# Reordering of the input stage and of the output turn/norm schedule, with a new PSUM bank assignment for the output tiles, in a hand-synchronised streaming encoder

A Trainium2 kernel in raw Bass, reviewed for correctness before it was run.

## The reference

~~~python
import jax, jax.numpy as jnp
from jax import lax
import numpy as np
D_MODEL = 1024
BATCH = 1
SEQ = 1024
DEPTH = 1
DEC_BATCH = 1
DEC_SEQ = 64
PAST_LEN = 512
CHUNK = 64
D_A = 512
D_B = 512
CONV_A = 31
CONV_B = 3
D_FF = 2816
CONV_F = 3
D_IN = 2 * D_A + 3 * D_B + 2 * D_MODEL
RMS_EPS = 1e-6
LN_EPS = 1e-5
kernel_name = "gated_parallel_conv_streaming_encoder"
def rms_norm(x, g):
    x32 = x.astype(jnp.float32)
    y = x32 * lax.rsqrt(jnp.mean(x32 * x32, axis=-1, keepdims=True) + RMS_EPS)
    return (y * g.astype(jnp.float32)).astype(x.dtype)
def layer_norm(x, g, b):
    x32 = x.astype(jnp.float32)
    mu = jnp.mean(x32, axis=-1, keepdims=True)
    xc = x32 - mu
    var = jnp.mean(xc * xc, axis=-1, keepdims=True)
    y = xc * lax.rsqrt(var + LN_EPS) * g.astype(jnp.float32) + b.astype(jnp.float32)
    return y.astype(x.dtype)
def causal_dwconv(h, prev, w):
    width, ch = w.shape
    hp = jnp.concatenate([prev.astype(h.dtype), h], axis=1)
    y = lax.conv_general_dilated(
        hp, w[:, None, :].astype(h.dtype), window_strides=(1,), padding="VALID",
        dimension_numbers=("NWC", "WIO", "NWC"), feature_group_count=ch)
    return y, hp[:, hp.shape[1] - (width - 1):, :]
def layer(x, st_a, st_b, st_f, norm1_g, w_in, b_gate, dw_a, b_dw_a, ln_a_g, ln_a_b, w_a_out,
          dw_b, w_b_out, w_o, norm2_g, w_up, dw_f, w_down):
    h = rms_norm(x, norm1_g)
    z = h @ w_in
    a_val, a_gate, b_g, c_g, b_val, gates = jnp.split(
        z, [D_A, 2 * D_A, 2 * D_A + D_B, 2 * D_A + 2 * D_B, 2 * D_A + 3 * D_B], axis=-1)
    u = a_val * jax.nn.sigmoid(a_gate)
    u, new_a = causal_dwconv(u, st_a, dw_a)
    u = jax.nn.silu(layer_norm(u + b_dw_a, ln_a_g, ln_a_b))
    y_a = u @ w_a_out
    v, new_b = causal_dwconv(c_g * b_val, st_b, dw_b)
    y_b = (b_g * v) @ w_b_out
    g = jax.nn.sigmoid(gates + b_gate)
    g_a, g_b = jnp.split(g, 2, axis=-1)
    x = x + (g_a * y_a + g_b * y_b) @ w_o
    h = rms_norm(x, norm2_g)
    f_gate, f_val = jnp.split(h @ w_up, 2, axis=-1)
    f_gate, new_f = causal_dwconv(f_gate, st_f, dw_f)
    x = x + (jax.nn.silu(f_gate) * f_val) @ w_down
    return x, new_a, new_b, new_f
def setup_inputs(seed: int = 0) -> dict:
    key = jax.random.key(seed)
    ks = jax.random.split(key, 24)
    f32 = jnp.float32
    nrm = lambda k, shape, s: jax.random.normal(k, shape, f32) * s
    return {
        "x_prompt": nrm(ks[0], (BATCH, SEQ, D_MODEL), 1.0),
        "x_sample": nrm(ks[1], (DEC_BATCH, DEC_SEQ, D_MODEL), 1.0),
        "cache_conv_a": nrm(ks[2], (DEPTH, DEC_BATCH, CONV_A - 1, D_A), 0.5),
        "cache_conv_b": nrm(ks[3], (DEPTH, DEC_BATCH, CONV_B - 1, D_B), 0.5),
        "cache_ffn_conv": nrm(ks[4], (DEPTH, DEC_BATCH, CONV_F - 1, D_FF), 0.5),
        "norm1_g": 1.0 + nrm(ks[5], (DEPTH, D_MODEL), 0.02),
        "w_in": nrm(ks[6], (DEPTH, D_MODEL, D_IN), D_MODEL ** -0.5),
        "b_gate": nrm(ks[7], (DEPTH, 2 * D_MODEL), 0.02),
        "dw_a": nrm(ks[8], (DEPTH, CONV_A, D_A), CONV_A ** -0.5),
        "b_dw_a": nrm(ks[9], (DEPTH, D_A), 0.02),
        "ln_a_g": 1.0 + nrm(ks[10], (DEPTH, D_A), 0.02),
        "ln_a_b": nrm(ks[11], (DEPTH, D_A), 0.02),
        "w_a_out": nrm(ks[12], (DEPTH, D_A, D_MODEL), D_A ** -0.5),
        "dw_b": nrm(ks[13], (DEPTH, CONV_B, D_B), CONV_B ** -0.5),
        "w_b_out": nrm(ks[14], (DEPTH, D_B, D_MODEL), D_B ** -0.5),
        "w_o": nrm(ks[15], (DEPTH, D_MODEL, D_MODEL), D_MODEL ** -0.5),
        "norm2_g": 1.0 + nrm(ks[16], (DEPTH, D_MODEL), 0.02),
        "w_up": nrm(ks[17], (DEPTH, D_MODEL, 2 * D_FF), D_MODEL ** -0.5),
        "dw_f": nrm(ks[18], (DEPTH, CONV_F, D_FF), CONV_F ** -0.5),
        "w_down": nrm(ks[19], (DEPTH, D_FF, D_MODEL), D_FF ** -0.5),
        "final_g": 1.0 + nrm(ks[20], (D_MODEL,), 0.02),
    }
def reference(x_prompt, x_sample, cache_conv_a, cache_conv_b, cache_ffn_conv, norm1_g, w_in, b_gate,
              dw_a, b_dw_a, ln_a_g, ln_a_b, w_a_out, dw_b, w_b_out, w_o, norm2_g, w_up, dw_f,
              w_down, final_g):
    n_p = x_prompt.shape[0]
    dt = x_prompt.dtype
    zero_a = jnp.zeros((n_p, CONV_A - 1, D_A), dt)
    zero_b = jnp.zeros((n_p, CONV_B - 1, D_B), dt)
    zero_f = jnp.zeros((n_p, CONV_F - 1, D_FF), dt)
    xp, xs = x_prompt, x_sample
    pa, pb, pf, sa, sb, sf = [], [], [], [], [], []
    for l in range(DEPTH):
        w_l = (norm1_g[l], w_in[l], b_gate[l], dw_a[l], b_dw_a[l], ln_a_g[l], ln_a_b[l], w_a_out[l],
               dw_b[l], w_b_out[l], w_o[l], norm2_g[l], w_up[l], dw_f[l], w_down[l])
        xp, na, nb, nf = layer(xp, zero_a, zero_b, zero_f, *w_l)
        pa.append(na); pb.append(nb); pf.append(nf)
        xs, na, nb, nf = layer(xs, cache_conv_a[l], cache_conv_b[l], cache_ffn_conv[l], *w_l)
        sa.append(na); sb.append(nb); sf.append(nf)
    y_prompt = rms_norm(xp, final_g)
    y_sample = rms_norm(xs, final_g)
    return (y_prompt, y_sample, jnp.stack(pa), jnp.stack(pb), jnp.stack(pf),
            jnp.stack(sa), jnp.stack(sb), jnp.stack(sf))
_drawn_inputs = setup_inputs
def setup_inputs(seed=0):
    import zlib
    import numpy as np
    out = dict(_drawn_inputs(seed))
    spreads = {}
    factors = {'b_gate': 8.0,
     'b_dw_a': 4.783,
     'ln_a_g': 7.39,
     'ln_a_b': 8.0,
     'norm2_g': 2.858,
     'final_g': 8.677,
     'cache_conv_b': 3.299}
    for name, (base, spread) in spreads.items():
        noise = np.random.default_rng([zlib.crc32(name.encode()), seed]).standard_normal(out[name].shape)
        drawn = base * np.exp(spread * noise) if base else spread * noise
        out[name] = __import__('jax').numpy.asarray(drawn.astype(out[name].dtype))
    for name, factor in factors.items():
        out[name] = (out[name] * factor).astype(out[name].dtype)
    return out
~~~

## The kernel before

This version passed the check below.

Parts that the change does not touch are left out, as marked.

~~~python
from contextlib import ExitStack
import concourse.bass as bass
from concourse import mybir
F32 = mybir.dt.float32
F32R = mybir.dt.float32r
ALU = mybir.AluOpType
ACT = mybir.ActivationFunctionType
P = 128
CHUNKS = 3
def streaming_encoder(nc: bass.Bass, ins, outs):
    D = ins["x_prompt"].shape[2]
    NP = ins["x_prompt"].shape[1]
    NS = ins["x_sample"].shape[1]
    TAPS_A, DA = ins["dw_a"].shape[1:]
    TAPS_B, DB = ins["dw_b"].shape[1:]
    TAPS_F, DF = ins["dw_f"].shape[1:]
    RMS_EPS, LN_EPS = 1e-6, 1e-5
    KD, KA, KB, KF = D // P, DA // P, DB // P, DF // P
    HA, H = TAPS_A - 1, TAPS_B - 1
    assert TAPS_F == TAPS_B == 3 and KA == KB == 4 and KD == 8 and KF % 2 == 0
    P0 = H
    S0 = 2 * H + NP
    W = S0 + NS
    CW = W // CHUNKS
    assert CW * CHUNKS == W and CW % 2 == 0 and CW <= 512
    UW = 2 * HA + NP + NS
    CVW = UW - HA
    US = 2 * HA + NP
    CS = HA + NP
    TILES = [(0, r, P, P0 + r) for r in range(0, NP, P)] + [(1, 0, NS, S0)]
    NT = len(TILES)
    SW = NT * P
    T3 = NT // CHUNKS
    CUTS = [0] + [P0 + T3 * P * c for c in range(1, CHUNKS)] + [W]
    CUT_LEN = [b - a for a, b in zip(CUTS, CUTS[1:])]
    assert T3 * CHUNKS == NT and 256 <= min(CUT_LEN) and max(CUT_LEN) <= 512
    N_A = 0
    N_B = N_A + 2 * KA
    N_P1 = N_B + 3 * KB
    N_P2 = N_P1 + 2 * KD
    N_WO = N_P2 + 2 * KD
    N_F = N_WO + KD
    G = KF // 2
    X_A, Y_A = 0, NT // 2
    X_B, Y_B = X_A + KA, Y_A + KA
    X_P1, Y_P1 = X_B + 3 * KB // 2, Y_B + 3 * KB // 2
    X_P2, Y_P2 = X_P1 + KD, Y_P1 + KD
    X_WO, Y_WO = X_P2 + KD, Y_P2 + KD
    X_F0, Y_F0 = X_WO + KD // 2, Y_WO + KD // 2
    X_F1, Y_F1 = X_F0 + 2, Y_F0 + 2
    X_DL = X_F1 + 6 * (G - 1)
    S_COLS = (NT + 1) // 2
    S_MEAN = S_COLS + 1
    S_VAR = S_MEAN + 2
    S_LNR = S_VAR + 1
    S_XT = S_LNR + 2
    S_STATE = S_XT + NT
    S_MS = S_STATE + 1
    S_R2 = S_MS + 1
    S_FST = S_R2 + 2
    S_END = S_FST + 1
    SKIP = (NT + 1) // 2
    Q_F = KB + 2 * KA
    PACKS = [
# ... lines 65 to 76 left out
    NC = n
    pack_at = [C[p[0][0]] for p in PACKS]
    at = [-(-nc.sbuf_base // 64) * 64]
    def place(name, shape, dtype, offset=None):
        size = 4
        for s in shape[1:]:
# ... lines 83 to 106 left out
    U_AT = KD * W - KA * UW
    u_in = mid[:, U_AT:].rearrange("p (c n) -> p c n", c=KA)
    merged = mid[:, :].rearrange("p (c n) -> p c n", c=KD)
    XHAT = 4
# ... lines 111 to 119 left out
    EA = KA * CVW
    EB = EA + CVW
    EC = EB + SW
# ... lines 123 to 135 left out
    ST_B = 2 * HA * KA
    ST_F = ST_B + 2 * H * KB
    def every(ap, first, count, step, k):
        return ap[:, first:first + count * step].rearrange("p (r c) -> p r c", c=step)[:, :, bass.ds(k, 1)]
    def col(name, k):
        return cols[:, bass.ds(C[name] + k, 1)]
    with ExitStack() as ctx:
        X = ctx.enter_context(nc.psum_tensor("X", [P, CHUNKS, 512], F32))
        Y = ctx.enter_context(nc.psum_tensor("Y", [P, CHUNKS, 512], F32))
        S = ctx.enter_context(nc.psum_tensor("S", [P, 2, 512], F32))
        S_flat = S[:, :, :].rearrange("p b n -> p (b n)")
        def sem(name):
            return ctx.enter_context(nc.semaphore(name))
# ... lines 149 to 153 left out
        stored = sem("stored")
        x_out, y_out, s_out = sem("x_out"), sem("y_out"), sem("s_out")
        unit_done, down_done, s_full, xt_done = sem("unit_done"), sem("down_done"), sem("s_full"), sem("xt_done")
        whi_done, wlo_done = sem("whi_done"), sem("wlo_done")
        wdhi_done, wdlo_done = sem("wdhi_done"), sem("wdlo_done")
        hhi_done, hlo_done = sem("hhi_done"), sem("hlo_done")
        qhi_done, qlo_done = sem("qhi_done"), sem("qlo_done")
        const_done, mean_done, rs_done, pads_done = sem("const_done"), sem("mean_done"), sem("rs_done"), sem("pads_done")
        warm = sem("warm")
        ss_done, sq_done, silu_done, state_done = sem("ss_done"), sem("sq_done"), sem("silu_done"), sem("state_done")
        xhat_done, hist_done, u_part, tap_done = sem("xhat_done"), sem("hist_done"), sem("u_part"), sem("tap_done")
        b_step, ln_step, prod_done, stat_step = sem("b_step"), sem("ln_step"), sem("prod_done"), sem("stat_step")
        f_step, y_done = sem("f_step"), sem("y_done")
        wo_part, added_part = sem("wo_part"), sem("added_part")
        value_part, ac_part, qhi_part, qlo_part = sem("value_part"), sem("ac_part"), sem("qhi_part"), sem("qlo_part")
        last_added = sem("last_added")
        def last_wo(c):
            return (wo_part, c + 1) if c < CHUNKS - 1 else (unit_done, N_F)
        def last_wo_added(c):
            return (added_part, c + 1) if c < CHUNKS - 1 else (y_out, Y_F0)
        LAST_BANKS = 4
        TURN_AT, NORM_AFTER = (1, 3, 5), (4, 6, 7)
        def rows3(ap):
            return ap.rearrange("p (c n) -> p c n", c=CHUNKS)
        def bank(b):
            return b[:, :, 0:CW]
        B_STEPS = 5
        F_STEPS = 6
        def input_banks(t, rows):
            b = Y[:, 1:3, :] if t % 2 else S[:, :, :]
            return b.rearrange("p b (k n) -> p (b k) n", n=P)[:, :, 0:rows]
        def output_banks(t):
            b = X[:, 0:2, :] if t == NT - 1 else Y[:, 1:3, :] if t % 2 else S[:, :, :]
            return b[0:TILES[t][2], :, :].rearrange("p b n -> p (b n)")
        w_in_cols = ins["w_in"].rearrange("l (k p) c -> p (l k) c", p=P)
        w_a_cols = ins["w_a_out"].rearrange("l (k p) c -> p (l k) c", p=P)
        w_b_cols = ins["w_b_out"].rearrange("l (k p) c -> p (l k) c", p=P)
        w_o_cols = ins["w_o"].rearrange("l (k p) c -> p (l k) c", p=P)
        w_up_cols = ins["w_up"].rearrange("l (k p) c -> p (l k) c", p=P)
        w_down_rows = ins["w_down"].rearrange("l (g k p) c -> (l g) p k c", p=P, k=2)
        x_rows = [ins["x_prompt"].rearrange("b s d -> (b s) d"), ins["x_sample"].rearrange("b s d -> (b s) d")]
        y_rows = [outs["y_prompt"].rearrange("b s d -> (b s) d"), outs["y_sample"].rearrange("b s d -> (b s) d")]
        AG, AV = DA, 0
        BG, BC, BV = 2 * DA, 2 * DA + DB, 2 * DA + 2 * DB
        GA = 2 * DA + 3 * DB
        GB = GA + D
        block = ctx.enter_context(nc.Block())
        @block.sync
        def _(sp):
            def x_load(t):
                g, r, rows, _ = TILES[t]
                if t >= 3:
                    sp.wait_ge(xhat_done, t - 2)
                    sp.wait_ge(ss_done, t - 2)
                sp.dma_start(x_slot[t % 3][0:rows, :], x_rows[g][r:r + rows, :]).then_inc(x_in[t % 3], 16)
            def load(src, c, n0, per=0, i=0, first=False):
                s, k = n0 % 2, src.shape[1]
                if not first:
                    n = n0 + per * i
                    sp.wait_ge(wlo_done, n - 1)
# ... lines 214 to 218 left out
            x_load(2)
            load(w_in_cols, AG, 0, first=True)
            x_load(3)
            load(w_in_cols, AV, 1, first=True)
# ... lines 223 to 259 left out
            n_out = 0
            sp.wait_ge(s_out, S_STATE + 1)
            for s, group in enumerate(("p", "s")):
                sp.dma_start(outs[f"new_conv_a_{group}"].rearrange("l b r (c p) -> (l b r c) p", p=P),
                             state_rows[0:HA * KA, s, :]).then_inc(stored, 16)
                sp.dma_start(outs[f"new_conv_b_{group}"].rearrange("l b r (c p) -> (l b r c) p", p=P),
                             state_rows[s * H * KB:(s + 1) * H * KB, 2, :]).then_inc(stored, 16)
            sp.wait_ge(s_out, S_FST + 1)
            for s, group in enumerate(("p", "s")):
                sp.dma_start(outs[f"new_ffn_conv_{group}"].rearrange("l b r (c p) -> (l b r c) p", p=P),
                             state_rows[s * H * KF:(s + 1) * H * KF, 3, :]).then_inc(stored, 16)
            for t, (g, r, rows, _) in enumerate(TILES):
                sp.wait_ge(y_done, t + 1)
                sp.dma_start(y_rows[g][r:r + rows, :], out_rows[0:rows, t, :]).then_inc(stored, 16)
            sp.wait_ge(stored, 16 * (6 + NT))
        @block.gpsimd
        def _(pool):
# ... lines 277 to 298 left out
            pool.memset(e_b[:, CVW:SW], 0.0).then_inc(pads_done, 1)
            pool.wait_ge(s_out, S_VAR + 1)
            pool.tensor_tensor(r9, m9, half, ALU.pow).then_inc(rs_done, 1)
            pool.wait_ge(qlo_done, KB + 2 * KA)
# ... lines 303 to 305 left out
            pool.memset(sq2, 0.0).then_inc(stat_step, 1)
            pool.wait_ge(s_out, S_MS + 1)
            pool.tensor_tensor(r9, m9, half, ALU.pow).then_inc(rs_done, 1)
            for t, (_, _, rows, _) in enumerate(TILES):
# ... lines 310 to 316 left out
        def _(pe):
            def products(dst, w_at, a, cols, k, first, last):
                hi, lo = a
                for p, (w, act) in enumerate(((w_at[0], hi), (w_at[0], lo), (w_at[1], hi))):
                    done = pe.matmul(dst, w, act[:, k, cols[0]:cols[1]], start=(first and p == 0), stop=(last and p == 2))
                return done
            def unit_weights(slot, k):
                return w_hi[:, slot, k * P:(k + 1) * P], w_lo[:, slot, k * P:(k + 1) * P]
            def chunk(b, c, slot, k_tiles, hi, lo, before=None, cuts=None):
                cols = (c * CW, c * CW + CW) if cuts is None else (cuts[c], cuts[c + 1])
                for k in range(k_tiles):
# ... lines 328 to 331 left out
                return last
            def unit(n0, per, i, free, uses, k_tiles, hi, lo, hooks=(), before=None, part=None, cuts=None):
                slot = n0 % 2
                b = (X, Y)[slot]
# ... lines 336 to 345 left out
            def turn_params():
                pe.wait_ge(params_in, 16 * sum(len(p) for p in PACKS))
                pe.wait_ge(s_out, S_COLS)
                for k, rows in enumerate(pack_rows):
                    last = pe.transpose(S[:, 0, pack_at[k]:pack_at[k] + rows], packs[0:rows, k, :],
                                        ident[0:rows, 0:rows])
                last.then_inc(s_full, 1)
            def turn_input(t):
# ... lines 354 to 358 left out
                for k in range(KD):
                    last = pe.transpose(b[:, first_bank + k // 4, (k % 4) * P:(k % 4) * P + rows],
                                        mid[0:rows, (t % XHAT) * D + k * P:(t % XHAT) * D + (k + 1) * P],
                                        ident[0:rows, 0:rows])
                last.then_inc(xt_done, 1)
            def turned(t):
                pe.wait_ge(s_out, 1 + t // 2)
                if t:
                    pe.wait_ge(y_out, (t + 1) // 2)
# ... lines 368 to 408 left out
            def mean_row(part):
                def run():
                    if part == 0:
                        pe.wait_ge(ln_step, 3)
                        pe.wait_ge(pads_done, 1)
                    pe.wait_ge(s_out, S_MEAN + part)
                    row_of(e_b, part)()
                return run
# ... lines 417 to 420 left out
            def ln_columns():
                pe.wait_ge(ln_step, 10)
                pe.wait_ge(s_out, S_VAR)
                sum_columns(e_b)
            def ln_row(part):
                def run():
                    if part == 0:
                        pe.wait_ge(ln_step, 11)
                    pe.wait_ge(s_out, S_LNR + part)
                    row_of(diag, part)()
                return run
# ... lines 432 to 441 left out
            def turn_residual(t, use, loads, s):
                rows = TILES[t][2] if isinstance(t, int) else P
                pe.wait_ge(xr_in[s], 16 * loads)
                pe.wait_ge(s_out, use)
                for k in range(KD):
                    last = pe.transpose(S[:, k // 4, (k % 4) * P:(k % 4) * P + rows],
# ... lines 448 to 455 left out
            for k in range(KD):
                pe.wait_ge(hlo_done, k + 1)
                for c in range(CHUNKS):
                    last = products(X[:, c, 0:CW], unit_weights(0, k), (h_hi, h_lo), (c * CW, c * CW + CW), k,
                                    k == 0, k == KD - 1)
            last.then_inc(unit_done, 1)
            turn_residual(NT - 1, S_XT + NT - 1, KD // 2 + 1, 0)
            unit(N_WO + 1, 2, 0, y_out, Y_WO, KD, h_hi, h_lo)
            with pe.Fori(1, KD // 2 - 1) as i:
                unit(N_WO, 2, i, x_out, X_WO + i, KD, h_hi, h_lo)
                unit(N_WO + 1, 2, i, y_out, Y_WO + i, KD, h_hi, h_lo)
            i = KD // 2 - 1
            unit(N_WO, 2, i, x_out, X_WO + i, KD, h_hi, h_lo)
            unit(N_WO + 1, 2, i, y_out, Y_WO + i, KD, h_hi, h_lo, part=wo_part)
            pe.wait_ge(state_done, 2)
            pe.wait_ge(b_step, B_STEPS * KB)
            pe.wait_ge(s_out, S_STATE)
            for s in range(2):
                pe.transpose(S[0:HA * KA, 0, s * P:(s + 1) * P], state[:, s * HA * KA:(s + 1) * HA * KA], ident[:, :])
            pe.transpose(S[0:2 * H * KB, 0, 2 * P:3 * P], state[:, ST_B:ST_F], ident[:, :]).then_inc(s_full, 1)
            def ffn_in(c):
                return lambda k: pe.wait_ge(hlo_done, KD + KD * c + k + 1)
            def rms_columns():
                pe.wait_ge(stat_step, 1 + KD)
                pe.wait_ge(s_out, S_MS)
                sum_columns(sq2)
            def rms_row(part):
                def run():
                    if part == 0:
                        pe.wait_ge(stat_step, KD + 2)
                    pe.wait_ge(s_out, S_R2 + part)
                    row_of(diag, part)()
                return run
            unit(N_F, 0, 0, x_out, X_F0, KD, h_hi, h_lo, (None, None, rms_columns), before=ffn_in)
            unit(N_F + 1, 0, 0, y_out, Y_F0, KD, h_hi, h_lo, (None, rms_row(0), rms_row(1)))
            unit(N_F + 2, 0, 0, x_out, X_F0 + 1, KD, h_hi, h_lo)
            unit(N_F + 3, 0, 0, y_out, Y_F0 + 1, KD, h_hi, h_lo)
            def down_weights(k, m):
                return wd_hi[:, k, m * P:(m + 1) * P], wd_lo[:, k, m * P:(m + 1) * P]
            def down(group, x_use, y_use):
                pe.wait_ge(wdlo_done, group + 1)
                pe.wait_ge(qlo_done, KB + 2 * KA + 2 * group + 2)
                for m in range(KD):
                    b, free, uses = ((Y, y_out, y_use), (X, x_out, x_use))[m % 2]
                    pe.wait_ge(free, uses + m // 2)
                    for c in range(CHUNKS):
                        for k in range(2):
                            last = products(b[:, c, 0:CW], down_weights(k, m), (q_hi, q_lo), (c * CW, c * CW + CW), k,
                                            k == 0, k == 1)
                    last.then_inc(down_done, 1)
            def ffn_units(i, **value_unit):
                xb, yb = X_F1 - 6 + 6 * i, Y_F1 - 6 + 6 * i
                unit(N_F, 4, i, x_out, xb, KD, h_hi, h_lo)
                down(i - 1, xb + 1, yb)
                unit(N_F + 1, 4, i, y_out, yb + 4, KD, h_hi, h_lo)
                unit(N_F + 2, 4, i, x_out, xb + 5, KD, h_hi, h_lo)
                unit(N_F + 3, 4, i, y_out, yb + 5, KD, h_hi, h_lo, **value_unit)
            with pe.Fori(1, G - 1) as i:
                ffn_units(i)
            ffn_units(G - 1, part=value_part, cuts=CUTS)
            pe.wait_ge(f_step, F_STEPS * (KF - 1) + 2)
            pe.wait_ge(s_out, S_FST)
            pe.transpose(S[0:2 * H * KF, 0, 0:P], state[:, ST_F:], ident[:, :]).then_inc(s_full, 1)
            def turn_output(t):
                _, _, rows, c0 = TILES[t]
                if t == NT - 1:
                    b, first_bank = X, 0
                else:
                    b, first_bank = ((S, 0), (Y, 1))[t % 2]
                    if t == 0:
                        pe.wait_ge(s_out, S_END)
                    if t >= 2:
                        pe.wait_ge(y_done, t - 1)
                for k in range(KD):
                    pe.wait_ge(last_added, (t // T3) * KD + k + 1)
                    last = pe.transpose(b[0:rows, first_bank + k // 4, (k % 4) * P:(k % 4 + 1) * P],
                                        stream[:, k, c0:c0 + rows], ident[:, :])
                last.then_inc(xt_done, 1)
            pe.wait_ge(wdlo_done, G)
            pe.wait_ge(qlo_done, Q_F + 2 * G - 1)
            for c in range(CHUNKS):
                pe.wait_ge(qlo_part, c + 1)
                for m in range(KD):
                    if c and m in TURN_AT:
                        turn_output((c - 1) * T3 + TURN_AT.index(m))
                    j = c * KD + m
                    if j >= LAST_BANKS:
                        pe.wait_ge(last_added, j - LAST_BANKS + 1)
                    elif j < CHUNKS:
                        pe.wait_ge(x_out, X_DL)
                    for k in range(2):
                        last = products((X, Y)[j % LAST_BANKS // CHUNKS][:, j % LAST_BANKS % CHUNKS, 0:CUT_LEN[c]],
                                        down_weights(k, m), (q_hi, q_lo), (CUTS[c], CUTS[c + 1]), k, k == 0, k == 1)
                    last.then_inc(down_done, 1)
            for t in range(NT - T3, NT):
                turn_output(t)
        @block.scalar
        def _(act):
            act.wait_ge(const_done, 3)
            act.activation(state_rows[:, 0, 0:NT], half, ACT.Square).then_inc(warm, 1)
            def split_hi(n0, per=0, i=0, k_tiles=KD, first=False):
                s = n0 % 2
                act.wait_ge(w_in[s], 16 * (n0 // 2 + 1) + 16 * (per // 2) * i)
                if not first:
                    act.wait_ge(unit_done, n0 - 1 + per * i)
                act.activation(w_hi[:, s, 0:k_tiles * P], w_raw[:, s, 0:k_tiles * P], ACT.Copy).then_inc(whi_done, 1)
            def square_rows(t):
                rows = TILES[t][2]
                act.wait_ge(x_in[t % 3], 16 * (t // 3 + 1))
                if t:
                    act.wait_ge(ss_done, t)
                act.activation(t1[0:rows, 0:D], x_slot[t % 3][0:rows, :], ACT.Square,
                               accum_out=ss[0:rows, t:t + 1]).then_inc(ss_done, 1)
            square_rows(0)
            square_rows(1)
            split_hi(0, first=True)
            for t, (_, _, rows, c0) in enumerate(TILES):
                if t + 2 < NT:
                    square_rows(t + 2)
                act.wait_ge(xt_done, t + 1)
                act.activation(h_hi[:, :, c0:c0 + rows], input_banks(t, rows), ACT.Copy).then_inc(hhi_done, 1)
                if t == 2:
                    split_hi(1, first=True)
            act.wait_ge(s_full, 1)
            act.activation(cols[:, :], S[:, 0, 0:NC], ACT.Copy).then_inc(s_out, 1)
            def sigmoid(b, dst, bias, n, out):
                act.wait_ge(unit_done, n + 1)
                act.activation(rows3(dst), bank(b), ACT.Sigmoid, bias=bias).then_inc(out, 1)
            with act.Fori(0, KA) as j:
                split_hi(N_A + 2, 2, j)
                act.wait_ge(y_out, Y_A + j)
                sigmoid(X, t0[:, :], 0.0, N_A + 2 * j, x_out)
                split_hi(N_A + 3, 2, j)
            act.wait_ge(y_out, Y_A + KA)
            for s, c0 in enumerate((HA + NP - HA, UW - HA)):
                act.activation(state[:, s * HA * KA:(s + 1) * HA * KA].rearrange("p (r c) -> p c r", c=KA),
                               u_in[:, :, c0:c0 + HA], ACT.Copy).then_inc(state_done, 1)
            with act.Fori(0, KB // 2) as b:
                for u in range(2):
                    bk, out = ((X, x_out), (Y, y_out))[u]
                    nb = N_B + 3 * u
                    split_hi(nb + 2, 6, b)
                    act.wait_ge(*((x_out, X_B + 3 * b), (y_out, Y_B + 3 * b + 1))[u])
                    act.wait_ge(unit_done, nb + 1 + 6 * b)
                    act.activation(rows3(t0[:, :]), bank(bk), ACT.Copy).then_inc(out, 1)
                    split_hi(nb + 3, 6, b)
                    split_hi(nb + 4, 6, b, k_tiles=KD)
                    use = (X_B + 3 * b + 2, Y_B + 3 * b + 3)[u]
                    act.wait_ge((x_out, y_out)[u], use)
                    act.activation(q_hi[:, bass.ds(2 * b + u, 1), H:W], t1[:, H:W].rearrange("p (a n) -> p a n", a=1),
                                   ACT.Copy).then_inc(qhi_done, 1)
            def mix_gates(n0, gate, i, temps_free):
                for u in range(2):
                    split_hi(n0 + 2 + u, 4, i, k_tiles=KB)
                    temps_free(u)
                    sigmoid((X, Y)[u], (t0, t1)[u][:, :], col("b_gate", gate + u + 2 * i), n0 + u + 4 * i,
# ... lines 612 to 625 left out
            def copy_row(dst, n, part, scale=1.0, width=CVW):
                act.wait_ge(s_full, n + 1 + part - SKIP)
                lo, hi = (0, 1024) if part == 0 else (1024, width)
                act.activation(dst[:, lo:hi], S_flat[:, 0:hi - lo], ACT.Copy, scale=scale).then_inc(s_out, 1)
            b_free(i)(0)
            split_hi(N_P1 + 2, 4, i, k_tiles=KB)
# ... lines 632 to 651 left out
            for c in range(KA):
                act.wait_ge(silu_done, c + 1)
                for a, b, n in ((0, P0, NP), (CS, S0, NS)):
                    act.activation(q_hi[:, c, b:b + n], cv[:, c, a:a + n], ACT.Copy).then_inc(qhi_done, 1)
            def a_free(i):
                def run(u):
# ... lines 658 to 660 left out
            def load_x(t, s, turned_before):
                act.wait_ge(s_full, turned_before)
                act.dma_start(xr[:, s * D:(s + 1) * D], x_rows[0][bass.ds(t * P, P), :]).then_inc(xr_in[s], 16)
            def residual(t, c0, rows, use):
                act.wait_ge(s_full, use + 1 - SKIP)
                act.wait_ge(qlo_done, KB + 2 * KA)
                act.activation(stream[:, :, bass.ds(c0, rows)],
                               S[:, :, :].rearrange("p b (k n) -> p (b k) n", n=P)[:, :, 0:rows],
                               ACT.Copy).then_inc(s_out, 1)
            def merged_hi(k):
                act.wait_ge(prod_done, k + 1)
                act.activation(h_hi[:, k, :], merged[:, k, :], ACT.Copy).then_inc(hhi_done, 1)
            def merge_pair(i, last=False):
                load_x(2 * i, 0, S_XT - SKIP + 2 * i)
# ... lines 675 to 699 left out
            for c in range(CHUNKS):
                act.wait_ge(*last_wo(c))
                for k in range(KD):
                    if k == KD - 1:
                        act.wait_ge(*last_wo_added(c))
                    act.activation(h_hi[:, k, c * CW:(c + 1) * CW], stream[:, k, c * CW:(c + 1) * CW], ACT.Copy,
                                   scale=col("norm2_g", k)).then_inc(hhi_done, 1)
            split_hi(N_WO + 3, 2, KD // 2 - 1)
            square_stream(KD // 2 - 1, 1)
            act.wait_ge(s_full, S_STATE + 1 - SKIP)
            act.activation(state_rows[0:HA * KA, 0:2, :].rearrange("p a n -> p (a n)"), S[0:HA * KA, 0, 0:2 * P],
                           ACT.Copy).then_inc(state_done, 1)
            act.activation(state_rows[0:2 * H * KB, 2, :], S[0:2 * H * KB, 0, 2 * P:3 * P], ACT.Copy).then_inc(s_out, 1)
            def silu(f):
                act.wait_ge(f_step, F_STEPS * f + 5)
                act.activation(sl, t1[:, :], ACT.Silu).then_inc(silu_done, 1)
            def ffn_hi(f, u, out, use):
                act.wait_ge(out, use)
                act.activation(q_hi[:, u, :], ac, ACT.Copy).then_inc(qhi_done, 1)
            def split_down(g):
                act.wait_ge(wd_in, 16 * g + 16)
                act.wait_ge(down_done, KD * g)
                act.activation(wd_hi[:, :, :].rearrange("p k c -> p (k c)"), wd_raw, ACT.Copy).then_inc(wdhi_done, 1)
            split_hi(N_F + 2)
            copy_row(rb2, S_R2, 0, 1.0, W)
# ... lines 725 to 745 left out
            yb = Y_F1 - 6 + 6 * i
            split_hi(N_F + 2, 4, i)
            silu(2 * i)
            split_hi(N_F + 3, 4, i)
            split_down(i)
            ffn_hi(2 * i, 0, y_out, yb + 5)
            silu(2 * i + 1)
            for c in range(CHUNKS):
                act.wait_ge(ac_part, c + 1)
                act.activation(q_hi[:, 1, CUTS[c]:CUTS[c + 1]], ac[:, CUTS[c]:CUTS[c + 1]], ACT.Copy).then_inc(qhi_part, 1)
            act.wait_ge(s_full, S_FST + 1 - SKIP)
            act.activation(state_rows[0:2 * H * KF, 3, :], S[0:2 * H * KF, 0, 0:P], ACT.Copy).then_inc(s_out, 1)
            for t, (_, _, rows, _) in enumerate(TILES):
                act.wait_ge(xt_done, NT + t + 1)
                act.wait_ge(ss_done, NT + t)
                act.activation(t0[0:rows, 0:D], output_banks(t), ACT.Square,
                               accum_out=ss[0:rows, t:t + 1]).then_inc(ss_done, 1)
        @block.vector
        def _(dve):
            def sub(out, full, hi, done):
                dve.tensor_tensor(out, full, hi.bitcast(F32), ALU.subtract).then_inc(done, 1)
            def split_lo(n0, per=0, i=0, k_tiles=KD):
                s, n = n0 % 2, k_tiles * P
                dve.wait_ge(whi_done, n0 + 1 + per * i)
                sub(w_lo[:, s, 0:n], w_raw[:, s, 0:n], w_hi[:, s, 0:n], wlo_done)
            def normalise(t):
                rows = TILES[t][2]
                dve.wait_ge(rs_done, t + 1)
                if t >= XHAT:
                    dve.wait_ge(xt_done, t - XHAT + 1)
                dve.scalar_tensor_tensor(mid[0:rows, (t % XHAT) * D:(t % XHAT + 1) * D], x_slot[t % 3][0:rows, :],
                                         rs[0:rows, t:t + 1], g1_row[0:rows, :], ALU.mult,
                                         ALU.mult).then_inc(xhat_done, 1)
            dve.wait_ge(g1_in, 16)
            normalise(0)
            normalise(1)
            split_lo(0)
            for t, (_, _, rows, c0) in enumerate(TILES):
                if t + 2 < NT:
                    normalise(t + 2)
                dve.wait_ge(hhi_done, t + 1)
                sub(h_lo[:, :, c0:c0 + rows], input_banks(t, rows), h_hi[:, :, c0:c0 + rows], y_out if t % 2 else s_out)
                if t == 2:
                    split_lo(1)
            dve.wait_ge(const_done, 11)
            dve.wait_ge(s_out, S_COLS + 1)
            dve.tensor_copy(u_in[:, :, US - HA:US],
                            cols[:, C["cache_conv_a"]:C["cache_conv_a"] + HA * KA].rearrange("p (r c) -> p c r", c=KA)
                            ).then_inc(hist_done, 1)
            dve.memset(res[:, EB:EB + H], 0.0).then_inc(hist_done, 1)
            def first_tap(c):
                dve.wait_ge(hist_done, 2)
                dve.tensor_scalar(res[:, bass.ds(c * CVW, CVW)], mid[:, bass.ds(U_AT + c * UW, CVW)],
                                  col("dw_a", c), col("b_dw_a", c), ALU.mult, ALU.add).then_inc(tap_done, 1)
            def tap(c, k):
                dve.wait_ge(tap_done, c * TAPS_A + k)
                dst = res[:, bass.ds(c * CVW, CVW)]
                dve.scalar_tensor_tensor(dst, mid[:, bass.ds(U_AT + c * UW + k, CVW)], col("dw_a", k * KA + c), dst,
                                         ALU.mult, ALU.add).then_inc(tap_done, 1)
            def glu(j):
                dve.wait_ge(x_out, X_A + j + 1)
                dve.wait_ge(unit_done, N_A + 2 * j + 2)
# ... lines 808 to 831 left out
            def mixer_b(b, u, taps):
# ... lines 833 to 851 left out
                out = v_row[:, H:W]
                dve.tensor_scalar(out, bw_in[:, 0:W - H], col("dw_b", c), None, ALU.mult).then_inc(b_step, 1)
                for k in range(1, TAPS_B):
                    dve.wait_ge(b_step, step + 2 + k)
# ... lines 856 to 897 left out
            split_lo(N_P1 + 2, 4, i, k_tiles=KB)
            dve.wait_ge(s_out, S_MEAN + 2)
            for c in range(KA):
                dve.tensor_tensor(cv[:, c, :], cv[:, c, :], e_c[:, 0:CVW], ALU.subtract).then_inc(ln_step, 1)
# ... lines 902 to 908 left out
            def moments(use, n, eps):
                dve.wait_ge(s_full, use + 1 - SKIP)
                dve.tensor_scalar(m9, S[:, 0, 0:NT], 1.0 / n, eps, ALU.mult, ALU.add).then_inc(s_out, 1)
            def diagonals(done, count):
                dve.wait_ge(rs_done, count)
# ... lines 914 to 922 left out
            merge_b(1, i, N_P1 + 3 + 4 * i)
            dve.wait_ge(s_out, S_LNR + 2)
            for c in range(KA):
                dve.tensor_tensor(cv[:, c, :], cv[:, c, :], e_c[:, 0:CVW], ALU.mult).then_inc(ln_step, 1)
# ... lines 927 to 939 left out
            def merged_lo(k):
                dve.wait_ge(hhi_done, NT + k + 1)
                sub(h_lo[:, k, :], merged[:, k, :], h_hi[:, k, :], hlo_done)
            with dve.Fori(0, KD // 2 - 1) as i:
# ... lines 944 to 957 left out
            merged_lo(KD - 1)
            dve.wait_ge(s_out, S_XT + NT)
            dve.wait_ge(pads_done, 3)
            def add_residual(i, u):
# ... lines 962 to 979 left out
            for c in range(CHUNKS):
# ... lines 981 to 984 left out
                for k in range(KD):
                    dve.wait_ge(hhi_done, NT + KD + c * KD + k + 1)
                    dve.scalar_tensor_tensor(h_lo[:, k, part], stream[:, k, part], col("norm2_g", k),
                                             h_hi[:, k, part].bitcast(F32), ALU.mult, ALU.subtract).then_inc(hlo_done, 1)
# ... lines 989 to 1002 left out
            def conv(f, k):
                out = t1[:, H:W]
                dve.wait_ge(f_step, F_STEPS * f + (1 if k == 0 else 2 + k))
                if k == 0:
                    dve.tensor_scalar(out, t0[:, 0:W - H], col("dw_f", f), None, ALU.mult).then_inc(f_step, 1)
                else:
                    dve.scalar_tensor_tensor(out, t0[:, k:k + W - H], col("dw_f", k * KF + f), out,
# ... lines 1010 to 1029 left out
            split_lo(N_F + 2)
            dve.wait_ge(s_out, S_R2 + 2)
            gate(0, N_F, X_F0)
            for k in range(TAPS_F):
# ... lines 1034 to 1073 left out
            with dve.Fori(1, G - 1) as i:
                ffn_group(i)
            ffn_group(G - 1, last=True)
            dve.wait_ge(f_step, F_STEPS * KF)
            for c in range(CHUNKS):
                part = slice(CUTS[c], CUTS[c + 1])
                dve.wait_ge(*((value_part, c + 1) if c < CHUNKS - 1 else (unit_done, N_F + 4 * G)))
                dve.tensor_tensor(ac[:, part], Y[:, c, 0:CUT_LEN[c]], sl[:, part], ALU.mult).then_inc(ac_part, 1)
                dve.wait_ge(qhi_part, c + 1)
                sub(q_lo[:, 1, part], ac[:, part], q_hi[:, 1, part], qlo_part)
            def final_norm(t):
                rows = TILES[t][2]
                dve.wait_ge(rs_done, NT + 2 + t + 1)
                dve.scalar_tensor_tensor(out_rows[0:rows, t, :], output_banks(t), rs[0:rows, t:t + 1],
                                         gf_row[0:rows, :], ALU.mult, ALU.mult).then_inc(y_done, 1)
            dve.wait_ge(gf_in, 16)
            for c in range(CHUNKS):
                part = slice(CUTS[c], CUTS[c + 1])
                for m in range(KD):
                    j = c * KD + m
                    dve.wait_ge(down_done, KD * (G - 1) + j + 1)
                    dve.tensor_tensor(stream[:, m, part],
                                      (X, Y)[j % LAST_BANKS // CHUNKS][:, j % LAST_BANKS % CHUNKS, 0:CUT_LEN[c]],
                                      stream[:, m, part], ALU.add).then_inc(last_added, 1)
                    if c and m in NORM_AFTER:
                        final_norm((c - 1) * T3 + NORM_AFTER.index(m))
            for t in range(NT - T3, NT):
                final_norm(t)
_INS = ["x_prompt", "x_sample", "cache_conv_a", "cache_conv_b", "cache_ffn_conv", "norm1_g", "w_in", "b_gate",
        "dw_a", "b_dw_a", "ln_a_g", "ln_a_b", "w_a_out", "dw_b", "w_b_out", "w_o", "norm2_g", "w_up", "dw_f",
        "w_down", "final_g"]
_OUTS = ["y_prompt", "y_sample", "new_conv_a_p", "new_conv_b_p", "new_ffn_conv_p",
         "new_conv_a_s", "new_conv_b_s", "new_ffn_conv_s"]
def kernel(**inputs):
    import concourse.bacc as bacc
    import numpy as np
    from concourse.bass_utils import run_bass_kernel_spmd
    nc = bacc.Bacc("TRN2", target_bir_lowering=False, num_devices=1, dynamic_dma_scratch_size=1024)
    arrays = {f"in_{n}": np.ascontiguousarray(inputs[n]) for n in _INS}
    shapes = {
        "y_prompt": inputs["x_prompt"].shape,
        "y_sample": inputs["x_sample"].shape,
    }
    for name in ("conv_a", "conv_b", "ffn_conv"):
# ... lines 1118 to 1120 left out
    ins = {n: nc.dram_tensor(f"in_{n}", arrays[f"in_{n}"].shape, F32, kind="ExternalInput").ap() for n in _INS}
    outs = {n: nc.dram_tensor(f"out_{n}", shapes[n], F32, kind="ExternalOutput").ap() for n in _OUTS}
    streaming_encoder(nc, ins, outs)
    got = run_bass_kernel_spmd(nc, [arrays], core_ids=[0])
    return tuple(got.results[0][f"out_{n}"] for n in _OUTS)
~~~

## The change

The change tightens the two ends of the kernel. At the start, ScalarE and VectorE handle the first turned input tiles before splitting the first weights, so TensorE gets its activations sooner. At the end, output transposes and final norms are spread over the last down-projection at listed (chunk, m) points. A table, `OUT_BANKS`, gives the three tail tiles X, S and Y in turn, so that the first tail tile need not wait for an earlier tile's norm. The broadcast of the second RMS scale also moves one chunk earlier.

~~~diff
--- before.py
+++ after.py
@@ -171,21 +171,23 @@
             return (wo_part, c + 1) if c < CHUNKS - 1 else (unit_done, N_F)
         def last_wo_added(c):
             return (added_part, c + 1) if c < CHUNKS - 1 else (y_out, Y_F0)
         LAST_BANKS = 4
-        TURN_AT, NORM_AFTER = (1, 3, 5), (4, 6, 7)
+        TURN_BEFORE = [(c, m) for c in range(1, CHUNKS) for m in (1, 3, 6)]
+        NORM_AFTER = [(1, 4), (1, 7), (2, 1), (2, 4), (2, 6), (2, 7)]
         def rows3(ap):
             return ap.rearrange("p (c n) -> p c n", c=CHUNKS)
         def bank(b):
             return b[:, :, 0:CW]
         B_STEPS = 5
         F_STEPS = 6
+        OUT_BANKS = [((S, 0), (Y, 1))[t % 2] for t in range(NT - T3)] + [(X, 0), (S, 0), (Y, 1)]
         def input_banks(t, rows):
             b = Y[:, 1:3, :] if t % 2 else S[:, :, :]
             return b.rearrange("p b (k n) -> p (b k) n", n=P)[:, :, 0:rows]
         def output_banks(t):
-            b = X[:, 0:2, :] if t == NT - 1 else Y[:, 1:3, :] if t % 2 else S[:, :, :]
-            return b[0:TILES[t][2], :, :].rearrange("p b n -> p (b n)")
+            b, first_bank = OUT_BANKS[t]
+            return b[0:TILES[t][2], first_bank:first_bank + 2, :].rearrange("p b n -> p (b n)")
         w_in_cols = ins["w_in"].rearrange("l (k p) c -> p (l k) c", p=P)
         w_a_cols = ins["w_a_out"].rearrange("l (k p) c -> p (l k) c", p=P)
         w_b_cols = ins["w_b_out"].rearrange("l (k p) c -> p (l k) c", p=P)
         w_o_cols = ins["w_o"].rearrange("l (k p) c -> p (l k) c", p=P)
@@ -486,9 +488,9 @@
                     pe.wait_ge(s_out, S_R2 + part)
                     row_of(diag, part)()
                 return run
             unit(N_F, 0, 0, x_out, X_F0, KD, h_hi, h_lo, (None, None, rms_columns), before=ffn_in)
-            unit(N_F + 1, 0, 0, y_out, Y_F0, KD, h_hi, h_lo, (None, rms_row(0), rms_row(1)))
+            unit(N_F + 1, 0, 0, y_out, Y_F0, KD, h_hi, h_lo, (rms_row(0), rms_row(1)))
             unit(N_F + 2, 0, 0, x_out, X_F0 + 1, KD, h_hi, h_lo)
             unit(N_F + 3, 0, 0, y_out, Y_F0 + 1, KD, h_hi, h_lo)
             def down_weights(k, m):
                 return wd_hi[:, k, m * P:(m + 1) * P], wd_lo[:, k, m * P:(m + 1) * P]
@@ -517,16 +519,14 @@
             pe.wait_ge(s_out, S_FST)
             pe.transpose(S[0:2 * H * KF, 0, 0:P], state[:, ST_F:], ident[:, :]).then_inc(s_full, 1)
             def turn_output(t):
                 _, _, rows, c0 = TILES[t]
-                if t == NT - 1:
-                    b, first_bank = X, 0
-                else:
-                    b, first_bank = ((S, 0), (Y, 1))[t % 2]
-                    if t == 0:
-                        pe.wait_ge(s_out, S_END)
-                    if t >= 2:
-                        pe.wait_ge(y_done, t - 1)
+                b, first_bank = OUT_BANKS[t]
+                if t == 0:
+                    pe.wait_ge(s_out, S_END)
+                used = [u for u in range(t) if OUT_BANKS[u] == OUT_BANKS[t]]
+                if used:
+                    pe.wait_ge(y_done, used[-1] + 1)
                 for k in range(KD):
                     pe.wait_ge(last_added, (t // T3) * KD + k + 1)
                     last = pe.transpose(b[0:rows, first_bank + k // 4, (k % 4) * P:(k % 4 + 1) * P],
                                         stream[:, k, c0:c0 + rows], ident[:, :])
@@ -535,10 +535,10 @@
             pe.wait_ge(qlo_done, Q_F + 2 * G - 1)
             for c in range(CHUNKS):
                 pe.wait_ge(qlo_part, c + 1)
                 for m in range(KD):
-                    if c and m in TURN_AT:
-                        turn_output((c - 1) * T3 + TURN_AT.index(m))
+                    if (c, m) in TURN_BEFORE:
+                        turn_output(TURN_BEFORE.index((c, m)))
                     j = c * KD + m
                     if j >= LAST_BANKS:
                         pe.wait_ge(last_added, j - LAST_BANKS + 1)
                     elif j < CHUNKS:
@@ -565,18 +565,28 @@
                 if t:
                     act.wait_ge(ss_done, t)
                 act.activation(t1[0:rows, 0:D], x_slot[t % 3][0:rows, :], ACT.Square,
                                accum_out=ss[0:rows, t:t + 1]).then_inc(ss_done, 1)
+            def input_hi(t):
+                _, _, rows, c0 = TILES[t]
+                act.wait_ge(xt_done, t + 1)
+                act.activation(h_hi[:, :, c0:c0 + rows], input_banks(t, rows), ACT.Copy).then_inc(hhi_done, 1)
             square_rows(0)
             square_rows(1)
+            input_hi(0)
+            square_rows(2)
             split_hi(0, first=True)
-            for t, (_, _, rows, c0) in enumerate(TILES):
+            input_hi(1)
+            square_rows(3)
+            input_hi(2)
+            square_rows(4)
+            split_hi(1, first=True)
+            square_rows(5)
+            input_hi(3)
+            for t in range(4, NT):
                 if t + 2 < NT:
                     square_rows(t + 2)
-                act.wait_ge(xt_done, t + 1)
-                act.activation(h_hi[:, :, c0:c0 + rows], input_banks(t, rows), ACT.Copy).then_inc(hhi_done, 1)
-                if t == 2:
-                    split_hi(1, first=True)
+                input_hi(t)
             act.wait_ge(s_full, 1)
             act.activation(cols[:, :], S[:, 0, 0:NC], ACT.Copy).then_inc(s_out, 1)
             def sigmoid(b, dst, bias, n, out):
                 act.wait_ge(unit_done, n + 1)
@@ -775,19 +785,27 @@
                     dve.wait_ge(xt_done, t - XHAT + 1)
                 dve.scalar_tensor_tensor(mid[0:rows, (t % XHAT) * D:(t % XHAT + 1) * D], x_slot[t % 3][0:rows, :],
                                          rs[0:rows, t:t + 1], g1_row[0:rows, :], ALU.mult,
                                          ALU.mult).then_inc(xhat_done, 1)
+            def input_lo(t):
+                _, _, rows, c0 = TILES[t]
+                dve.wait_ge(hhi_done, t + 1)
+                sub(h_lo[:, :, c0:c0 + rows], input_banks(t, rows), h_hi[:, :, c0:c0 + rows], y_out if t % 2 else s_out)
             dve.wait_ge(g1_in, 16)
             normalise(0)
             normalise(1)
+            input_lo(0)
+            normalise(2)
+            input_lo(1)
             split_lo(0)
-            for t, (_, _, rows, c0) in enumerate(TILES):
+            input_lo(2)
+            normalise(3)
+            normalise(4)
+            split_lo(1)
+            for t in range(3, NT):
+                input_lo(t)
                 if t + 2 < NT:
                     normalise(t + 2)
-                dve.wait_ge(hhi_done, t + 1)
-                sub(h_lo[:, :, c0:c0 + rows], input_banks(t, rows), h_hi[:, :, c0:c0 + rows], y_out if t % 2 else s_out)
-                if t == 2:
-                    split_lo(1)
             dve.wait_ge(const_done, 11)
             dve.wait_ge(s_out, S_COLS + 1)
             dve.tensor_copy(u_in[:, :, US - HA:US],
                             cols[:, C["cache_conv_a"]:C["cache_conv_a"] + HA * KA].rearrange("p (r c) -> p c r", c=KA)
@@ -1094,10 +1112,10 @@
                     dve.wait_ge(down_done, KD * (G - 1) + j + 1)
                     dve.tensor_tensor(stream[:, m, part],
                                       (X, Y)[j % LAST_BANKS // CHUNKS][:, j % LAST_BANKS % CHUNKS, 0:CUT_LEN[c]],
                                       stream[:, m, part], ALU.add).then_inc(last_added, 1)
-                    if c and m in NORM_AFTER:
-                        final_norm((c - 1) * T3 + NORM_AFTER.index(m))
+                    if (c, m) in NORM_AFTER:
+                        final_norm(NORM_AFTER.index((c, m)))
             for t in range(NT - T3, NT):
                 final_norm(t)
 _INS = ["x_prompt", "x_sample", "cache_conv_a", "cache_conv_b", "cache_ffn_conv", "norm1_g", "w_in", "b_gate",
         "dw_a", "b_dw_a", "ln_a_g", "ln_a_b", "w_a_out", "dw_b", "w_b_out", "w_o", "norm2_g", "w_up", "dw_f",
~~~

## The check

The check is the build for the chip, then a run in the instruction-level simulator with its race detector on. The run must end, and the outputs must be finite and agree with the reference within bounds. The ways it can end:

A. it passes
B. a data race: two accesses to the same memory (SBUF, PSUM or DRAM) that nothing orders, a PSUM bank conflict among them
C. a semaphore race: a wait that different increments can meet, or an increment or clear that is not ordered with a wait and can change what the wait sees
D. deadlock or hang: instructions wait on each other for ever, whether the build finds the cycle, the simulator stops, or the run times out
E. NaN or inf turns up in an output or on the way
F. wrong values: finite, but they differ from the reference by more than the check allows
G. a read of memory that was never written or still holds another tile's data, or an access out of bounds
H. the build refuses the kernel: no space, an operand or instruction that the hardware rules do not allow, or a check of the builder such as low-precision accumulation
I. the chip stops the program with an error

## The review, before the run

Sizes: NT = 9, T3 = 3, KD = 8, CUTS = [0, 386, 770, 1092], CUT_LEN = 386, 384, 322. The last down-projection has j = 0..23, and j % 4 selects X0, X1, X2 or Y0.

**Output banks, the riskiest area.** `OUT_BANKS` gives t = 0..5 alternately S and Y[1:3], then t = 6 X[0:2], t = 7 S, t = 8 Y[1:3].
- Reuse of S and Y is covered by `pe.wait_ge(y_done, used[-1] + 1)`. The waits are t2≥1, t3≥2, t4≥3, t5≥4, t7≥5 and t8≥6, each naming the previous user's norm.
- For t = 6 `used` is empty, because no earlier output tile had X. X0 and X1 were, however, just used by the down-projection: j = 20 in X0 and j = 21 in X1. VectorE reads them in the `stream` adds, which raise `last_added` to 21 and 22.
- The only waits in `turn_output(6)` are `pe.wait_ge(last_added, (t // T3) * KD + k + 1)`, which is 17 + k.
- k = 0..3 write X0 and wait for 17..20. The add of j = 20 is covered only indirectly: `turn_output(5)`, before j = 22, waits for `y_done` ≥ 4, and `final_norm(3)` follows that add on VectorE.
- k = 4 writes X[0:128, 1, 0:128] after `last_added` ≥ 21. That proves only that j = 20 was added. The add of j = 21 reads X[:, 1, 0:322] and brings the count to 22.
- Nothing earlier on TensorE covers this. j = 22 waits for 19, j = 23 for 20, and `y_done` ≥ 4 precedes the add of j = 21 in VectorE's order.
- The transpose write and the VectorE read of X1 are therefore unordered and overlap in bytes, in one bank and the same quadrants. Per the PSUM page of the Trainium skill, a TensorE write and a VectorE read on one bank and quadrant must be kept apart by a semaphore.
- The old version used X only for t = 8. By then `turn_output(6)` and `turn_output(7)` had waited for `last_added` ≥ 24, so X needed no wait of its own. Moving X to t = 6 drops that cover.
- In time, VectorE probably finishes j = 21 during the transposes of tile 5 and the products of j = 22 and 23, so values would likely be right. A detector that goes by required semaphore counts still sees the pair as unordered.

**Deadlock at the tail.** Norms run after j = 12, 15, 17, 20, 22 and 23; turns run before j = 9, 11, 14, 17, 19 and 22. Each turn waits for a norm whose add belongs to a product already issued. Each norm's tile was turned earlier. No cycle.

**ScalarE and pool chain.** `xt_done`, `ss_done` and `rs_done` still count tiles in order 0..8. `output_banks` follows the same table as `turn_output`, so readers and writer agree on banks.

**Input stage.**
- `input_hi` and `input_lo` still run in order 0..8, so `hhi_done`, `s_out` and `y_out` keep their meaning.
- `whi_done` and `wlo_done` still count split 0, then split 1.
- `square_rows(5)` needs `x_load(5)`, hence `xhat_done` ≥ 3. `normalise(2)` gives that after `input_lo(0)`, and `input_hi(0)` is early on ScalarE.
- `normalise(3)` now follows `input_lo(2)`, which needs only turn 2. `normalise(4)` waits for `xt_done` ≥ 1.
- `split_lo(0)` now follows `input_lo(1)`. This would hang only if TensorE needed weights before turning tile 1; chunk 0 spans 364 columns and needs tiles 0 to 2 anyway.

**RMS hook.** `(rms_row(0), rms_row(1))` keeps the waits on `stat_step` and `s_out`. `rms_row(1)` needs only part 0's `copy_row`, which follows `split_hi(N_F + 2)` and so needs only unit N_F. The tuple is shorter than CHUNKS; the empty default suggests short tuples are handled, but that body is not shown.

**Numerics, shapes, uninitialised reads.** Arithmetic is unchanged. Tile 8 has 64 rows and both sides slice to 64.

Least trust: tile 6's transposes into X at k = 4, against the VectorE add of j = 21.

Chances: A 13%, B 77%, C 2%, D 3%, E 0.5%, F 2%, G 0.5%, H 1.5%, I 0.5%.

Forecast: B

## The result

The version failed with a data race.

~~~text
PsumBankConflict: PSUM bank conflict (core 0): PE WRITE(X) and the earlier DVE READ(X) both use PSUM bank 1, partitions 0-31, and nothing orders them: the earlier instruction is DVE instruction #737 and engine PE is only synchronized with DVE instructions through #736. Two engines may not access one 2048-byte PSUM bank within the same 32-partition quadrant at the same time, reads included and whether or not their bytes overlap (here partitions 0-127 on DVE and 0-127 on PE): the bank is one single-ported RAM per partition and the hardware does not arbitrate. On trn2 the NEFF runs to completion and NRT reports TRAINIUM_NC_ERROR_TYPE_PSUM_COLLISION (NRT_EXEC_COMPLETED_WITH_ERR, code 1004), a colliding read can return corrupted data and a colliding Activation or DVE write is mostly dropped; measured for every pairing of a PE write, an Activation read or write and a DVE read or write in one block, clean across quadrants and across banks. Order the two with a semaphore wait, or put them on different banks. (neuron-cc's scheduler fences such pairs, in a pass concourse does not run; Tile serializes the accesses to each PSUM bank.)
Prior Instruction I-6804 : DVE TensorTensor wait:S[down_done]>=102 out=[dt.float32@res_54_set+6230:[[8736, 128], [1, 322]]] in=[dt.float32@X_set+512:[[1536, 128], [1, 322]], dt.float32@res_54_set+6230:[[8736, 128], [1, 322]]] op=AluOpType.add  update:S[last_added]++1
Current Instruction I-4215 :  PE Matmult wait:S[last_added]>=21 out=[dt.float32@X_set+512:[[1536, 128], [1, 128]]] in=[dt.float32@ident_62_set:[[128, 128], [1, 128]], dt.float32@res_54_set+5138:[[8736, 128], [1, 128]]] start_tensor_calc=True stop_tensor_calc=True is_transpose=True tile_size=(128, 128) tile_position=(0, 0) 
~~~

## The repair

A later version passed the same check. Against the failing version:

~~~diff
--- before.py
+++ after.py
@@ -521,19 +521,22 @@
             def turn_output(t):
                 _, _, rows, c0 = TILES[t]
                 b, first_bank = OUT_BANKS[t]
                 if t == 0:
                     pe.wait_ge(s_out, S_END)
                 used = [u for u in range(t) if OUT_BANKS[u] == OUT_BANKS[t]]
                 if used:
                     pe.wait_ge(y_done, used[-1] + 1)
                 for k in range(KD):
-                    pe.wait_ge(last_added, (t // T3) * KD + k + 1)
+                    added = (t // T3) * KD + k + 1
+                    if b is X:
+                        added = max(added, CHUNKS * KD - LAST_BANKS + 1 + k // 4)
+                    pe.wait_ge(last_added, added)
                     last = pe.transpose(b[0:rows, first_bank + k // 4, (k % 4) * P:(k % 4 + 1) * P],
                                         stream[:, k, c0:c0 + rows], ident[:, :])
                 last.then_inc(xt_done, 1)
             pe.wait_ge(wdlo_done, G)
             pe.wait_ge(qlo_done, Q_F + 2 * G - 1)
             for c in range(CHUNKS):
                 pe.wait_ge(qlo_part, c + 1)
                 for m in range(KD):
                     if (c, m) in TURN_BEFORE:
~~~

## Why

The new line `OUT_BANKS = [((S, 0), (Y, 1))[t % 2] for t in range(NT - T3)] + [(X, 0), (S, 0), (Y, 1)]` gives PSUM tensor X, banks 0 and 1, to output tile 6. Before the change only the last tile, t = 8, used X.

In `turn_output`, the reuse guard looks only at earlier output tiles: `used = [u for u in range(t) if OUT_BANKS[u] == OUT_BANKS[t]]`. For t = 6 this list is empty, so no `y_done` wait is made. X was nevertheless just in use by the last down-projection, whose product j goes to slot j % 4 of X0, X1, X2, Y0. So j = 20 uses X0 and j = 21 uses X1.

The only wait left in tile 6 is `pe.wait_ge(last_added, (t // T3) * KD + k + 1)`, which is 17 + k. That wait orders the read of `stream` block k. It was not written to free X.

At k = 4 the output is bank `first_bank + k // 4` = 1, and the wait is for 21. The count 21 means that the add of j = 20 is done. The add of j = 21 reads X1 and itself raises the count to 22, so it is not covered.

The message matches by number:
- The DVE instruction waits for `down_done` >= 102. With G = 11, KD * (G - 1) + j + 1 = 102 gives j = 21.
- Its input is `X_set+512`, bank 1, with 322 columns, which is `CUT_LEN[2]`.
- The PE instruction is a transpose waiting for `last_added` >= 21. It writes `X_set+512` and reads at 5138 = 4 * 1092 + 770, that is, k = 4 at column 770, the start of tile 6.

"Only synchronized with DVE instructions through #736" fits as well. `turn_output(5)` waits for `y_done` >= 4, which is `final_norm(3)`. It follows the add of j = 20 and directly precedes the add of j = 21, so #736 is most likely that norm and #737 the add. TensorE's own products give less cover: j = 22 waits for 19 and j = 23 for 20.

The old code was safe because t = 8 came after `turn_output(6)` and `turn_output(7)`, whose last waits were for 24.

The repair adds, for `b is X`, `added = max(added, CHUNKS * KD - LAST_BANKS + 1 + k // 4)`, which is 21 for bank 0 and 22 for bank 1. The wait at k = 4 rises from 21 to 22, so it now waits for the add that read X1. TensorE issues in order, so k = 5..7 follow, and their own waits of 22, 23 and 24 are unchanged by the maximum.

For k = 0..3 the waits rise to 21. Bank 0 was already covered through `y_done` >= 4, so this part makes an indirect order explicit. Whether raising k = 4 alone passes was not run.

This is a cure and does not merely silence the check: the bank's last reader now signals before its next writer starts. It adds no cycle, because product j = 21 is issued before tile 6 is turned. The later version passed.

The reordered input stage, the earlier `rms_row` hooks, and the new `NORM_AFTER` and `TURN_BEFORE` points are left as they were by the repair, and the repaired version passes with them.

Not settled: how close in time the two accesses came. The tool calls the read the earlier one, but prints no times.

## On a chip

It could do harm. By the PSUM page of the Trainium skill, a TensorE write and a VectorE read on one bank and quadrant at the same time raise `PSUM_COLLISION`, the run ends with status 1004, and the reader mostly gets wrong data; by the code, a transpose that came first would also overwrite a sum not yet added to `stream`. Whether the two would really meet on a chip is not shown, since no chip run is given and the simulator saw the read first.

## The review in hindsight

The review was right and named the exact pair. The deciding step was "k = 4 writes X[0:128, 1, 0:128] after `last_added` ≥ 21. That proves only that j = 20 was added." It put the value waited for beside the value that the reader of X1 would raise, 22, and the tool's two instructions agree: the PE one waits for `last_added` >= 21, and the DVE one, with `down_done` >= 102, is the add of j = 21, which raises the count to 22.

Two further steps made the conclusion firm. It looked for indirect cover from the products j = 22 and j = 23 and from `y_done` ≥ 4, and found that all of it stops before the add of j = 21. That same search explains why bank 0 drew no report. It also asked why the old use of X was safe, and found the cover in the waits of tiles 6 and 7, which the move of X to tile 6 lost.

Its remark that the values would likely be right agrees with the tool calling the read the earlier access, but no run shows the values. No real flaw is visible in the path to the forecast.

## What to carry to other kernels

When a change gives a PSUM bank to a different or earlier user, list every previous user of that bank, including those from another phase of the kernel, and find the waits that prove the last access by each other engine done. A guard built from one table of uses, like `used` here, does not see users outside the table. Compare the semaphore value waited for with the value the last reader itself raises: one too few means that this wait does not order that reader, even if it usually runs earlier, and some other wait has to be found that does. A bank that needed no wait of its own may have been covered by waits of neighbours, so a reordering has to prove that cover again.
